# A change to a kernel

A Trainium2 kernel in Tile. Each change is traced through the code before it is run; then its result is given, and at the end why.

## The inputs

From the reference program:

~~~python
D_MODEL = 1024
BATCH = 1
SEQ = 1024
DEPTH = 2
N_MIXERS = 2
HEAD_DIM_A = 64
DIL_GROUPS = ((128, 1), (512, 4), (2048, 16))
HEADS_PER_GROUP_A = 6
N_HEADS_A = HEADS_PER_GROUP_A * len(DIL_GROUPS)
WIDTH_A = N_HEADS_A * HEAD_DIM_A
N_BUCKETS = 32
T5_MAX_DISTANCE = 1024
N_HEADS_B = 16
QK_NOPE_DIM = 64
QK_ROPE_DIM = 32
V_HEAD_DIM = 64
Q_LORA_RANK = 256
KV_LORA_RANK = 128
WIDTH_B = N_HEADS_B * V_HEAD_DIM
IN_B = Q_LORA_RANK + KV_LORA_RANK + QK_ROPE_DIM + WIDTH_B
ROPE_THETA = 10000.0
Q_BLOCK = 128
DEPTH_A = (DEPTH + N_MIXERS - 1) // N_MIXERS
DEPTH_B = DEPTH // N_MIXERS
DEEPNORM_ALPHA = (2.0 * DEPTH) ** 0.25
DEEPNORM_BETA = (8.0 * DEPTH) ** -0.25
LN_EPS = 1e-5
RMS_EPS = 1e-6
NEG_INF = -1e30
kernel_name = "hybrid_dilated_mla_encoder"
_drawn_inputs = setup_inputs
def setup_inputs(seed: int = 0) -> dict:
    key = jax.random.key(seed)
    ks = jax.random.split(key, 20)
    nrm = jax.random.normal
    D = D_MODEL
    x = nrm(ks[0], (BATCH, SEQ, D), jnp.float32)
    c = nrm(ks[1], (BATCH, D), jnp.float32)
    rel_bias = 0.2 * nrm(ks[2], (N_BUCKETS, N_HEADS_A), jnp.float32)
    ada_w = 0.5 * D ** -0.5 * nrm(ks[3], (DEPTH, D, 3 * D), jnp.float32)
    ada_b = 0.02 * nrm(ks[4], (DEPTH, 3 * D), jnp.float32)
    ln_g = 1.0 + 0.05 * nrm(ks[5], (DEPTH, D), jnp.float32)
    ln_b = 0.02 * nrm(ks[6], (DEPTH, D), jnp.float32)
    a_w_in = D ** -0.5 * nrm(ks[7], (DEPTH_A, D, 4 * WIDTH_A), jnp.float32)
    a_w_in = a_w_in.at[:, :, 2 * WIDTH_A:3 * WIDTH_A].multiply(DEEPNORM_BETA)
    a_w_out = DEEPNORM_BETA * WIDTH_A ** -0.5 * nrm(ks[8], (DEPTH_A, WIDTH_A, D), jnp.float32)
    b_w_in = D ** -0.5 * nrm(ks[9], (DEPTH_B, D, IN_B), jnp.float32)
    b_q_norm = 1.0 + 0.05 * nrm(ks[10], (DEPTH_B, Q_LORA_RANK), jnp.float32)
    b_w_uq = Q_LORA_RANK ** -0.5 * nrm(ks[11], (DEPTH_B, Q_LORA_RANK, N_HEADS_B * (QK_NOPE_DIM + QK_ROPE_DIM)), jnp.float32)
    b_kv_norm = 1.0 + 0.05 * nrm(ks[12], (DEPTH_B, KV_LORA_RANK), jnp.float32)
    b_w_ukv = KV_LORA_RANK ** -0.5 * nrm(ks[13], (DEPTH_B, KV_LORA_RANK, N_HEADS_B, QK_NOPE_DIM + V_HEAD_DIM), jnp.float32)
    b_w_ukv = b_w_ukv.at[..., QK_NOPE_DIM:].multiply(DEEPNORM_BETA).reshape(
        DEPTH_B, KV_LORA_RANK, N_HEADS_B * (QK_NOPE_DIM + V_HEAD_DIM))
    b_w_out = DEEPNORM_BETA * WIDTH_B ** -0.5 * nrm(ks[14], (DEPTH_B, WIDTH_B, D), jnp.float32)
    return {"x": x, "c": c, "rel_bias": rel_bias, "ada_w": ada_w, "ada_b": ada_b,
            "ln_g": ln_g, "ln_b": ln_b, "a_w_in": a_w_in, "a_w_out": a_w_out,
            "b_w_in": b_w_in, "b_q_norm": b_q_norm, "b_w_uq": b_w_uq, "b_kv_norm": b_kv_norm,
            "b_w_ukv": b_w_ukv, "b_w_out": b_w_out}
def setup_inputs(seed=0):
    import zlib
    import numpy as np
    out = dict(_drawn_inputs(seed))
    spreads = {}
    factors = {'c': 4.708,
     'rel_bias': 8.0,
     'ada_w': 4.559,
     'ada_b': 8.0,
     'a_w_in': 8.0,
     'a_w_out': 8.0,
     'b_w_in': 5.026,
     'b_q_norm': 8.0,
     'b_w_uq': 8.0,
     'b_kv_norm': 8.0,
     'b_w_ukv': 3.494,
     'b_w_out': 5.159}
    for name, (base, spread) in spreads.items():
        noise = np.random.default_rng([zlib.crc32(name.encode()), seed]).standard_normal(out[name].shape)
        drawn = base * np.exp(spread * noise) if base else spread * noise
        out[name] = __import__('jax').numpy.asarray(drawn.astype(out[name].dtype))
    for name, factor in factors.items():
        out[name] = (out[name] * factor).astype(out[name].dtype)
    return out
~~~

## The kernel

This version passes the check below. Parts that the changes do not touch are left out, as marked.

~~~python
import itertools
import math
import numpy as np
import concourse.bass as bass
import concourse.tile as tile
from concourse import mybir
F32 = mybir.dt.float32
F32R = mybir.dt.float32r
AF = mybir.ActivationFunctionType
ALU = mybir.AluOpType
AX = mybir.AxisListType
PSUM = bass.MemoryType.PSUM
DRAM = bass.MemoryType.DRAM
P = 128
S = 1024
D = 1024
NK = D // P
NPAIR_A = 9
NPAIR_B = 8
ALPHA = math.sqrt(2.0)
NEG = -1e30
MAX_F = 3.0e38
SHARE = (7, 5, 7, 7, 7, 7, 7, 7)
ZEROS = (10, 2, 4, 4)
AHEAD = 1.08
HALVES = (slice(0, 512), slice(512, 1024))
LAST = (slice(0, 512), slice(512, 768), slice(768, 1024))
FIXED = {mybir.EngineType.PE, mybir.EngineType.SP}
ORDERED = FIXED | {mybir.EngineType.Activation, mybir.EngineType.DVE}
def f32(ap):
    return ap.bitcast(F32)
def weave(*gens):
    live = [[g, 0.0, float(total)] for g, total in gens]
    while live:
        it = min(live, key=lambda e: e[1] / e[2])
        try:
            it[1] += next(it[0])
        except StopIteration:
            live.remove(it)
def steps(gen, n):
    for _ in itertools.islice(gen, n):
        yield 1.0
def chain(*gens):
    for g in gens:
        yield from g
class Trunk:
    def __init__(self, nc, tc, A, out):
        self.nc, self.tc, self.A, self.out = nc, tc, A, out
        self.n = 0
        self.bias = {}
    def nm(self, s):
        self.n += 1
        return f"{s}_{self.n}"
    def gt(self, dt=F32, name="g", shape=(P, 1024)):
        return self.G.tile(list(shape), dt, tag="g", name=self.nm(name))
    def ht(self, dt=F32, name="h", shape=(P, 1024)):
        return self.H.tile(list(shape), dt, tag="h", name=self.nm(name))
    def bank(self, name="b"):
        return self.PS.tile([P, 512], F32, tag="b", name=self.nm(name))
    def mm3(self, out, wh, wl, xh, xl, start, stop):
        mm = self.nc.tensor.matmul
        mm(out, wh, xh, start=start, stop=False)
        mm(out, wh, xl, start=False, stop=False)
        mm(out, wl, xh, start=False, stop=stop)
    def w_load(self, src, width=1024):
        t = self.gt(F32, "wraw")
        self.nc.sync.dma_start(t[:, :width], src)
        return t
    def w_split(self, raw, width=1024, lo_engine=None):
        h, l = self.gt(F32R, "wh"), self.gt(F32R, "wl")
        self.nc.scalar.activation(h[:, :width], raw[:, :width], AF.Copy)
        (lo_engine or self.nc.gpsimd).tensor_tensor(l[:, :width], raw[:, :width], f32(h[:, :width]), op=ALU.subtract)
        return h, l
    def run(self):
        nc, tc, A = self.nc, self.tc, self.A
        with tc.tile_pool(name="C", bufs=1) as self.C, tc.tile_pool(name="G", bufs=33) as self.G, tc.tile_pool(
            name="DR", bufs=1, space=DRAM
        ) as self.DR:
            self.PS_cm = tc.tile_pool(name="PS", bufs=8, space=PSUM)
            self.PS = self.PS_cm.__enter__()
            self.PB_cm = tc.tile_pool(name="PB", bufs=1, space=PSUM)
            with tc.tile_pool(name="KP", bufs=1) as self.KP:
# ... lines 83 to 87 left out
            with tc.manual_schedule(engines=FIXED):
                with tc.tile_pool(name="M", bufs=1) as self.M, tc.tile_pool(name="H", bufs=14) as self.H, tc.tile_pool(
                    name="BS", bufs=1
                ) as self.BS:
                    self.layer_a_gate()
                    self.b_in = self.layer_b_in()
                    self.layer_a_out()
                    for _ in self.b_in:
                        pass
                    with tc.manual_schedule(engines=ORDERED):
                        self.layer_b_attention()
                    self.layer_b_out()
                    self.PB_cm.__exit__(None, None, None)
    def consts(self):
        nc, A = self.nc, self.A
        C = self.C
        self.ident = C.tile([P, P], F32, name="ident")
        self.ones = C.tile([P, 1], F32, name="ones")
        nc.gpsimd.memset(self.ones, 1.0)
        self.ones_r = C.tile([P, P], F32R, name="ones_r")
        self.eps = C.tile([P, 2], F32, name="eps")
        nc.gpsimd.memset(self.eps[:, 0:1], 1e-5)
        nc.gpsimd.memset(self.eps[:, 1:2], 1e-6)
        self.sc = C.tile([P, NK], F32, name="sc")
        self.bcol = C.tile([P, NK, 2], F32, name="bcol")
        self.mcol = C.tile([P, NK, 2], F32, name="mcol")
        self.bcol1 = C.tile([P, 4, NK], F32, name="bcol1")
        self.mcol1 = C.tile([P, 2, NK], F32, name="mcol1")
        self.stat = [C.tile([P, 2, 6, 8], F32, name=f"stat{g}") for g in range(3)]
    def startup(self):
        nc, A, KP = self.nc, self.A, self.KP
        sync = nc.sync
        zt = self.gt(F32R, "zeros")
        nc.vector.memset(f32(zt)[:, 0:640], 0.0)
        pz = self.bank("pz")
        def zeros(n):
            for _ in range(n):
                nc.tensor.matmul(pz, zt[:, 0:P], zt[:, P : P + 512], start=True, stop=True)
# ... lines 126 to 128 left out
        def load_ada(dd):
            t = [self.gt(F32, "ada") for _ in range(2)]
            for j in range(2):
                sync.dma_start(t[j], A["ada_ss0"][dd, :, j * 1024 : (j + 1) * 1024])
            return t
        def load_x(dd, parts=(slice(0, 1024),)):
            t = self.gt(F32, "xc")
            for sl in parts:
                sync.dma_start(t[:, sl], A["xt"][dd][:, sl])
            return t
        def load_d(dd):
            adas[dd], xcs[dd] = load_ada(dd), load_x(dd)
# ... lines 141 to 157 left out
        def mod_acc(dd):
            w = [adas[dd][k // 4][:, (k % 4) * 256 : (k % 4) * 256 + 256] for k in range(8)]
            n = SHARE[dd]
            a = KP.tile([P, 256], F32, tag="ot", bufs=3, name=self.nm("acc"))
            nc.vector.tensor_scalar(a, w[0], self.sc[:, 0:1], None, op0=ALU.mult)
            for k in range(1, n):
                nc.vector.scalar_tensor_tensor(a, w[k], self.sc[:, k : k + 1], a, op0=ALU.mult, op1=ALU.add)
            accs[dd] = [(w[k], self.sc[:, k : k + 1]) for k in range(n, 8)] + [(a, self.ones)]
        def mod_sums(dd):
            parts = accs.pop(dd)
            pm = pms[dd] = self.bank("pm")
            for i, (w, x) in enumerate(parts):
                for j in range(2):
                    nc.tensor.matmul(
                        pm[:, j : j + 1], w[:, j * P : j * P + P], x, start=i == j == 0, stop=i == len(parts) - 1,
                        skip_group_check=True,
                    )
                    yield 1.0
        def mod_col(dd):
            pm = pms.pop(dd)
            for j in range(2):
                nc.scalar.activation(
                    self.mcol[:, dd, j : j + 1], pm[:, j : j + 1], AF.Identity, bias=self.bcol[:, dd, j : j + 1]
                )
        def u_hi(dd, sl=slice(0, 1024)):
            if sl.start == 0:
                self.uh[dd], self.ul[dd] = self.gt(F32R, "uh"), self.gt(F32R, "ul")
            x, shift, scale = xcs[dd], self.mcol[:, dd, 0:1], self.mcol[:, dd, 1:2]
            nc.scalar.activation(self.uh[dd][:, sl], x[:, sl], AF.Identity, bias=shift, scale=scale)
            if dd:
                nc.scalar.activation(x[:, sl], x[:, sl], AF.Identity, bias=shift, scale=scale)
            else:
                nc.vector.tensor_scalar(x[:, sl], x[:, sl], scale, shift, op0=ALU.mult, op1=ALU.add)
        def u_lo(dd, sl=slice(0, 1024)):
            nc.vector.tensor_tensor(self.ul[dd][:, sl], xcs[dd][:, sl], f32(self.uh[dd][:, sl]), op=ALU.subtract)
        def all_of(gen):
            for _ in gen:
                pass
        def in_block(dd, blocks=(0, 1, 2)):
# ... lines 197 to 210 left out
            for b, n, w, u, hf in todo:
# ... lines 212 to 217 left out
                yield 1.0
        def split(b):
            whl.append(self.w_split(raws[b], lo_engine=nc.vector))
        zeros(ZEROS[0])
# ... lines 222 to 263 left out
        for b, hf in ((0, 0), (1, 0), (0, 1), (1, 1), (2, 0), (2, 1)):
# ... lines 265 to 268 left out
    def bias_load(self):
        nc, A = self.nc, self.A
        rb = self.KP.tile([33, P], F32, name="rb")
        oh = self.KP.tile([33, 3 * 512], F32, tag="vt", bufs=1, name="oh")
        nc.sync.dma_start(oh, A["onehot"])
        nc.scalar.dma_start(self.sc, A["c"])
        nc.scalar.dma_start(rb, A["rel_bias"])
        self.bias_in = rb, oh
        self.pl = {}
        self.lines = self.KP.tile([96, 512], F32, name="lines")
        self.lines_d = [self.DR.tile([6, 512], F32, name=f"lines_d{g}") for g in range(3)]
    def bias_line(self, g, copy=True):
        rb, oh = self.bias_in
        pl = self.pl[g] = self.bank("pl")
        self.nc.tensor.matmul(pl, rb, oh[:, g * 512 : g * 512 + 512], start=True, stop=True)
        if copy:
            self.bias_copy(g)
    def bias_copy(self, g):
        rows = slice(32 * g, 32 * g + 6)
        self.nc.scalar.copy(self.lines[rows, :], self.pl.pop(g)[rows, :])
    def bias_write(self, g):
        self.nc.gpsimd.dma_start(self.lines_d[g], self.lines[32 * g : 32 * g + 6, :])
    def bias_tile(self, head):
# ... lines 292 to 295 left out
        bt = self.KP.tile([P, 3, 256], F32, tag="bias", bufs=2, name=self.nm("bias"))
# ... lines 297 to 307 left out
    def a_prefetch(self, b):
        if self.a_next <= b and self.a_next < self.A["wa"].shape[0]:
            self.a_queue[self.a_next] = self.w_load(self.A["wa"][self.a_next])
            self.a_next += 1
    def a_dest(self, p):
        g = p // 3
        d = {}
        if g < 2:
            d["qh"], d["ql"] = [self.gt(F32R, "qh") for _ in range(2)], self.gt(F32R, "ql")
            d["k"] = [self.KP.tile([P, 1152], F32R, tag=f"k{e}", bufs=2, name=self.nm("k")) for e in range(2)]
            d["vT"] = self.KP.tile([P, 1152], F32, tag="vT", bufs=1, name=self.nm("vT"))
# ... lines 319 to 322 left out
        else:
            d["q"] = self.gt(F32, "q2")
            d["k"] = self.KP.tile([P, 1152], F32, tag="k0", bufs=2, name=self.nm("k2"))
            d["vT"] = self.KP.tile([P, 1152], F32, tag="vT", bufs=1, name=self.nm("vT2"))
        return d
    def a_view(self, t, g, hf, pad):
        if g == 0:
            return t[:, pad + hf * 512 : pad + hf * 512 + 512]
        if g == 1:
            return t[:, 0:1024].rearrange("p (r j) -> p r j", r=4)[:, :, hf * 128 : hf * 128 + 128]
        return t[:, 0:1024].rearrange("p (i j) -> p i j", i=8)[:, :, hf * 64 : hf * 64 + 64]
    def a_evac(self, kind, p, d, hf, ps):
        nc = self.nc
        g = p // 3
# ... lines 337 to 362 left out
    def a_vtok(self, p, d):
# ... lines 364 to 367 left out
        d["vt"] = self.KP.tile(shape, dt, tag="vt", bufs=1, name=self.nm("vt"))
# ... lines 369 to 383 left out
    def a_proj(self, p):
        d = self.a_dst[p] = self.a_dest(p)
        for kind in "qkv":
            for hf, ps, cost in self.a_block():
                if ps is not None:
                    self.a_evac(kind, p, d, hf, ps)
                yield cost
# ... lines 391 to 397 left out
        for hf in range(2):
# ... lines 399 to 410 left out
    def a_units(self, p):
        g = p // 3
        return 4 if g < 2 else 2
    def zero_padded(self, dt):
        z = [
            [self.KP.tile([P, 256], dt, tag=f"zq{e}{i}", bufs=1, name=self.nm("zq" + "fr"[dt == F32R])) for i in range(2)]
            for e in range(2)
        ]
        for e in range(2):
            for t in z[e]:
                self.nc.gpsimd.memset(f32(t)[64 - 64 * e : 128 - 64 * e, :], 0.0)
        return z
    def a_attn(self, p):
# ... lines 424 to 431 left out
        stage = self.zq
        def staged(i):
            e, up = i // 4, i % 4
            own = slice(64 * e, 64 * e + 64)
            src = (d["ql"] if g < 2 else d["q"])[own, up * 256 : up * 256 + 256]
            nc.gpsimd.tensor_copy(stage[e][i % 2][own, :], f32(src) if g < 2 else src)
        def front(i):
# ... lines 439 to 444 left out
            sb = self.KP.tile([P, 512], F32, tag="sb", bufs=3, name=self.nm("sb"))
# ... lines 446 to 473 left out
        def middle(i):
# ... lines 475 to 479 left out
            if g == 2:
                h = self.KP.tile([P, 256], F32, tag="ot", bufs=3, name=self.nm("pt2"))
# ... lines 482 to 495 left out
        def back(i):
# ... lines 497 to 526 left out
            if up % 2 == 1:
# ... lines 528 to 540 left out
                else:
                    tmp = self.KP.tile([P, 512], F32, tag="ot", bufs=3, name=self.nm("ot"))
                    nc.scalar.copy(tmp[mine, :], po[other, :])
                    nc.vector.tensor_tensor(dst, src(po[mine, :]), src(tmp[mine, :]), op=ALU.add)
        cost = self.a_cost[g]
# ... lines 546 to 565 left out
    def layer_a_attention(self):
        nc = self.nc
        self.o = {}
        self.rows_d = self.DR.tile([2, 1, 1024], F32, name="rows_d")
        nc.vector.tensor_copy(self.ones_r, self.ones.to_broadcast([P, P]))
        self.pt0 = []
        for i in range(2):
            self.pt0.append([self.KP.tile([P, 1024], F32R, name=f"pt0{x}{i}") for x in "hl"])
# ... lines 574 to 589 left out
    def a_early_gates(self, n):
        for b in range(n):
            t = self.early[b] = self.gt(F32, "graw")
            for hf, ps, cost in self.a_block():
                if ps is not None:
                    self.nc.scalar.copy(t[:, hf * 512 : hf * 512 + 512], ps)
                yield cost
    def merge_lines(self):
        nc = self.nc
        X, Y = self.ht(F32, "X"), self.ht(F32, "Y")
        part = lambda t, i, n=1: t[0:48, i * P : (i + n) * P]
        stat_d = self.DR.tile([2, 2, 48, P], F32, name="stat_d")
        self.f_d = self.DR.tile([3, 6, 1024], F32, name="f_d")
# ... lines 603 to 624 left out
        V = nc.vector
        def got(s, g):
            t = part(X, 3 * s + g)
            return t if g == 0 else t.rearrange("p (r j) -> p j r", j=32 if g == 1 else 16)
        def put(i, g):
            t = part(Y, i)
            return t if g == 0 else t.rearrange("p (j r) -> p j r", j=32 if g == 1 else 16)
# ... lines 632 to 638 left out
        V.tensor_tensor(part(Y, 3), part(Y, 3), part(Y, 4), op=ALU.add)
        V.tensor_tensor(part(Y, 3), part(Y, 3), part(Y, 5), op=ALU.add)
# ... lines 641 to 645 left out
    def factors(self, b):
        t = self.fs[b] = self.ht(F32, "f")
        for e in range(2):
            h = 2 * (b % 3) + e
            self.nc.sync.dma_start(t[64 * e : 64 * e + 64, :], self.f_d[b // 3, h : h + 1, :].to_broadcast([64, 1024]))
    def y_block(self, b):
        nc = self.nc
        if b + 2 < NPAIR_A:
            self.factors(b + 2)
        o = self.o[b]
        nc.vector.tensor_tensor(o, o, self.fs.pop(b), op=ALU.mult)
        nc.gpsimd.tensor_tensor(o, o, self.gs.pop(b), op=ALU.mult)
    def ada_rows(self, rows, acc, slots, h, l, bank, row_tile):
        nc, A = self.nc, self.A
        jobs = [(r, hf, k) for r in rows for hf in range(2) for k in range(8)]
        def load(s):
            if s < len(jobs):
                r, hf, k = jobs[s]
                nc.sync.dma_start(slots[s % 3], A["ada_row"][r, k, :, hf * 512 : hf * 512 + 512])
        load(0)
        load(1)
        for s, (r, hf, k) in enumerate(jobs):
# ... lines 668 to 697 left out
    def ada_first(self):
        t = [self.KP.tile([P, 1152], F32, tag="k1", bufs=2, name=self.nm("ada")) for _ in range(2)]
        slots = [t[0][:, 512:1024], t[1][:, 0:512], t[1][:, 512:1024]]
        h, l = self.pt0[0][0][:, 0:512], self.pt0[0][1][:, 0:512]
        row = lambda: self.KP.tile([P, 512], F32, tag="ot", bufs=3, name=self.nm("row"))
        return self.ada_rows(range(3), t[0][:, 0:512], slots, h, l, self.bank, row)
    def ada_last(self):
        t = [self.gt(F32, "ada") for _ in range(3)]
        hl = self.gt(F32R, "adhl")
        slots = [t[1][:, 0:512], t[1][:, 512:1024], t[2][:, 0:512]]
        return self.ada_rows(
            (3,), t[0][:, 0:512], slots, hl[:, 0:512], hl[:, 512:1024], self.mbank, lambda: t[0][:, 512:1024]
        )
    def ada_row(self, r):
        t = self.ht(F32, "row")
        self.nc.sync.dma_start(t, self.rows_d[r].to_broadcast([P, 1024]))
        return t
    def ln_row(self, i):
        t = self.ht(F32, "lnrow")
        self.nc.sync.dma_start(t, self.A["ln"][i : i + 1, :].to_broadcast([P, 1024]))
        return t
    def layer_a_gate(self):
        nc, A = self.nc, self.A
# ... lines 721 to 736 left out
    def layer_a_out(self):
        nc, A = self.nc, self.A
        n = NPAIR_A
        self.u1, self.active, self.waiting, self.pumped = {}, [], [], 0
        self.xn_d = self.DR.tile([8, P, 1024], F32, name="xn_d")
        raws, hl, yts, xr = {}, {}, {}, {}
        self.modulation_cols()
        def fetch(w):
            if w < 2 * n:
                raws[w] = self.w_load(A["wo_a"][w % n])
        def prep(w):
            sw, b = divmod(w, n)
            hl[w] = self.w_split(raws.pop(w), lo_engine=nc.vector if sw else nc.gpsimd)
            yt = yts[w] = self.gt(F32R, "yt")
            src = self.o[b][:, sw * 512 : sw * 512 + 512]
            nc.scalar.activation(yt[:, 0:512], src, AF.Copy)
            nc.vector.tensor_tensor(yt[:, 512:1024], src, f32(yt[:, 0:512]), op=ALU.subtract)
        def residual(t):
            xr[t] = self.gt(F32, "xr")
            nc.sync.dma_start(xr[t], A["x"][t * P : t * P + P, :])
        def product(w, i):
            h, l = hl[w]
            yt = yts[w]
            ts = slice(i * P, i * P + P)
            tl = slice(512 + i * P, 512 + i * P + P)
            for hf in range(2):
                ns = slice(hf * 512, hf * 512 + 512)
                self.mm3(ps[i][hf], yt[:, ts], yt[:, tl], h[:, ns], l[:, ns], w % n == 0, w % n == n - 1)
        def gated(i, t):
            z = self.gt(F32, "z")
            for hf in range(2):
                ns = slice(hf * 512, hf * 512 + 512)
                nc.vector.tensor_tensor(z[:, ns], ps[i][hf], gate[:, ns], op=ALU.mult)
            self.waiting.append(self.a_norm(t, z, xr.pop(t)))
        fetch(0)
        fetch(1)
        prep(0)
        gate = self.ada_row(0)
        ps = self.a_banks()
# ... lines 776 to 785 left out
        ps = self.a_banks()
# ... lines 787 to 812 left out
    def a_banks(self):
        return [[self.bank("po") for _ in range(2)] for _ in range(4)]
    def modulation_cols(self):
        V = self.nc.vector
        sh, sc = self.mcol1[:, 0, :], self.mcol1[:, 1, :]
        g, b = self.bcol1[:, 2, :], self.bcol1[:, 3, :]
        V.tensor_scalar(sc, sc, 1.0, None, op0=ALU.add)
        V.tensor_tensor(b, b, sc, op=ALU.mult)
        V.tensor_tensor(sh, b, sh, op=ALU.add)
        V.tensor_tensor(sc, g, sc, op=ALU.mult)
    def pump(self, n=1):
        for _ in range(n):
            self.pumped += 1
            if self.waiting and self.pumped % 2 == 1:
                self.active.append(self.waiting.pop(0))
            for g in list(self.active):
                if next(g, None) is None:
                    self.active.remove(g)
    def norm_stages(self, z, other, a, eps):
        nc = self.nc
        mv = self.M.tile([P, 6], F32, tag="mv", bufs=5, name=self.nm("mv"))
# ... lines 834 to 844 left out
    def a_norm(self, i, z, xr):
        nc = self.nc
        yield from self.norm_stages(z, xr, ALPHA, self.eps[:, 0:1])
        nc.gpsimd.dma_start(self.xn_d[i], z)
        self.u1[i] = z
    def b_lat_weights(self, j):
        if j == 0:
            self.wl = []
        nc = self.nc
        raw = self.ht(F32, "wlraw")
        nc.sync.dma_start(raw[:, 0:832], self.A["wlat"][:, j * 832 : j * 832 + 832])
        h, l = self.ht(F32R, "wlh"), self.ht(F32R, "wll")
        nc.scalar.activation(h[:, 0:832], raw[:, 0:832], AF.Copy)
        nc.gpsimd.tensor_tensor(l[:, 0:832], raw[:, 0:832], f32(h[:, 0:832]), op=ALU.subtract)
        self.wl.append((h, l))
    def layer_b_in(self):
        nc, A = self.nc, self.A
        wl = self.wl
        nb = self.M.tile([P, 512], F32, tag="rden", bufs=2, name="normb")[:, 0:384]
        nc.sync.dma_start(nb, A["bnorm"].to_broadcast([P, 384]))
        nc.vector.tensor_scalar(nb[:, 0:256], nb[:, 0:256], 96.0**-0.5, None, op0=ALU.mult)
        ktab = self.M.tile([P, 512], F32, tag="rden", bufs=2, name="ktab")
        ktab = ktab[:, 0:256].rearrange("p (i a c) -> p i a c", i=8, a=2)
        nc.sync.dma_start(ktab, A["ktab"])
        U = [[(self.gt(F32R, "u1h"), self.gt(F32R, "u1l")) for _ in range(2)] for _ in range(4)]
        self.lat = [(self.gt(F32R, "lath"), self.gt(F32R, "latl")) for _ in range(3)]
        self.kb = [[self.ht(F32R, "kb") for _ in range(2)] for _ in range(2)]
        self.kr = self.M.tile([P, 512], F32R, name="kr")
# ... lines 873 to 892 left out
        def latents(i):
# ... lines 894 to 900 left out
            ss = self.M.tile([P, 4], F32, tag="ss", bufs=2, name=self.nm("ss"))
            tmp = self.M.tile([P, 64], F32, tag="krt", bufs=1, name=self.nm("krt"))
# ... lines 903 to 921 left out
        def latents_t(i):
# ... lines 923 to 927 left out
            for h, l, rows, j in dst:
                src = pt[rows, j * P : j * P + P]
                nc.scalar.copy(h, src)
                nc.vector.tensor_tensor(l, src, f32(h), op=ALU.subtract)
            sl = slice((i % 4) * P, (i % 4) * P + P)
            for rows in ((slice(0, P),) if i < 4 else (slice(32, 64), slice(96, 128))):
                nc.scalar.copy(self.kr[rows, sl], pt[rows, 3 * P : 4 * P])
            nc.vector.tensor_tensor(
                self.kb[0][1][64:96, c : c + P], pt[32:64, 3 * P : 4 * P], f32(self.kr[32:64, sl]), op=ALU.subtract
            )
        transposes(0, (0, 1))
# ... lines 939 to 954 left out
        latents_t(6)
        self.wu, self.wv, self.q, self.gT, self.rope_d = {}, {}, {}, [], {}
        def gate(b, hf, bank):
            if hf == 0:
                self.gT.append(self.gt(F32, "gT"))
            h, l = ready[b]
            ps = bank("pg")
            for kb in range(NK):
                ks = slice(kb * P, kb * P + P)
                uh, ul = (t[:, (kb % 2) * 512 : (kb % 2) * 512 + 512] for t in U[kb // 2][hf])
                self.mm3(ps, h[:, ks], l[:, ks], uh, ul, kb == 0, kb == NK - 1)
                if 2 <= b <= 4 and kb % 2:
                    next(gate1, None)
                yield 648.0
            nc.scalar.activation(self.gT[b][:, hf * 512 : hf * 512 + 512], ps, AF.Silu)
        gate1 = None
        for b in range(8):
            if b + 2 < 8:
                gq[b + 2] = self.bw_load(b + 2)
            first = gate(b, 0, self.bank if b < 2 else self.mbank)
            if b < 7:
                for _ in first:
                    pass
            else:
                weave((first, 5184.0), (self.b_turn_first(), 2600.0))
            if b == 0:
                latents_t(7)
            if b + 1 < 8:
                ready[b + 1] = self.bw_split(gq.pop(b + 1))
            if b < 6:
                for _ in gate(b, 1, self.bank if b < 2 else self.mbank):
                    pass
            if b == 1:
                self.PS_cm.__exit__(None, None, None)
                self.PB = self.PB_cm.__enter__()
            if b == 0:
                self.kb.append([self.ht(F32R, "kb") for _ in range(2)])
                self.b_rope_rows()
            if b == 1:
                gate1 = self.ada_last()
            if b == 2:
                self.wuraw = {}
                self.b_wload(0)
                self.b_weights(0)
                self.b_tab()
        for _ in gate1:
            pass
        weave((chain(gate(6, 1, self.mbank), gate(7, 1, self.mbank)), 10368.0), (self.b_qk_first(), 4500.0))
    def bw_load(self, b):
        t = self.ht(F32, "wgraw")
        self.nc.sync.dma_start(t, self.A["wg_b"][b])
        return t
    def bw_split(self, raw):
        h, l = self.ht(F32R, "wgh"), self.ht(F32R, "wgl")
        self.nc.scalar.activation(h, raw, AF.Copy)
        self.nc.gpsimd.tensor_tensor(l, raw, f32(h), op=ALU.subtract)
        return h, l
    def b_wload(self, p):
        if p >= NPAIR_B:
            return
        A, BS = self.A, self.BS
        raw = BS.tile([P, 640], F32, tag="wuraw", bufs=1, name=self.nm("wuraw"))
        n = 384 if p % 2 else 640
        self.nc.sync.dma_start(raw[:, 0:n], A["wu_o" if p % 2 else "wu_e"][p // 2])
        rv = None
        if p % 2 == 0:
            rv = BS.tile([P, 256], F32, tag="wvraw", bufs=1, name=self.nm("wvraw"))
            self.nc.sync.dma_start(rv, A["wv"][p // 2])
        self.wuraw[p] = raw, rv, n
    def b_weights(self, p):
        nc, BS = self.nc, self.BS
        raw, rv, n = self.wuraw.pop(p)
        h = BS.tile([P, 640], F32R, tag="wuh", bufs=1, name=self.nm("wuh"))
        l = BS.tile([P, 640], F32R, tag="wul", bufs=1, name=self.nm("wul"))
        nc.scalar.activation(h[:, 0:n], raw[:, 0:n], AF.Copy)
        nc.gpsimd.tensor_tensor(l[:, 0:n], raw[:, 0:n], f32(h[:, 0:n]), op=ALU.subtract)
        self.wu[p] = (h, l)
        if rv is not None:
            h = BS.tile([P, 256], F32R, tag="wvh", bufs=1, name=self.nm("wvh"))
            l = BS.tile([P, 256], F32R, tag="wvl", bufs=1, name=self.nm("wvl"))
            nc.scalar.activation(h, rv, AF.Copy)
            nc.gpsimd.tensor_tensor(l, rv, f32(h), op=ALU.subtract)
            self.wv[p // 2] = (h, l)
        self.b_wload(p + 1)
    def b_v(self, quad, j):
        nc = self.nc
        h, l = self.wv[quad]
        if j == 0:
            self.vq[quad] = []
        elif j == 3:
            self.wv.pop(quad)
        ch, cl = self.lat[2]
        ps = self.mbank()
        for n in range(2):
            ts = slice((2 * j + n) * P, (2 * j + n) * P + P)
            self.mm3(ps[:, n * 256 : n * 256 + 256], ch[:, ts], cl[:, ts], h, l, True, True)
        def split():
            t = self.gt(F32R, "vq")
            self.vq[quad].append(t)
            t = t.rearrange("p (a q c) -> p a q c", a=4, c=64)
            src = ps.rearrange("p (a e c) -> p a e c", a=4, e=2)
            hi, lo = t[:, :, 0:4:3, :], t[:, :, 1:3, :]
            nc.scalar.copy(hi, src)
            nc.vector.tensor_tensor(lo, src, f32(hi), op=ALU.subtract)
        return split
    def b_rope_rows(self):
        dma, first = self.nc.gpsimd.dma_start, self.kb[0][1]
        for j in range(2):
            dma(first[96:128, j * 512 : j * 512 + 512], self.kr[32 * j : 32 * j + 32, :])
        for n in (1, 2):
            dma(self.kb[n][1][64:128, :], first[64:128, :])
    def b_product(self, w, c, sl):
        h, l = w
        ps = self.mbank()
        for kb in range(2):
            ws = slice(c + kb * P, c + kb * P + P)
            self.mm3(ps, h[:, ws], l[:, ws], self.lat[kb][0][:, sl], self.lat[kb][1][:, sl], kb == 0, kb == 1)
        return ps
    def b_tab(self):
        self.cs = self.ht(F32, "cs")
        self.nc.sync.dma_start(self.cs, self.A["qtab"])
    def b_rope_store(self, rd, ab, sl, engine):
        nc = self.nc
        hl = self.ht(F32R, "rope")
        nc.scalar.activation(hl[:, 0:512], ab[:, 0:512], AF.Copy)
        engine.tensor_tensor(hl[:, 512:1024], ab[:, 0:512], f32(hl[:, 0:512]), op=ALU.subtract)
        for a in range(2):
            for x in range(2):
                nc.sync.dma_start(rd[:, x, a, :, sl], f32(hl[64 * a : 64 * a + 64, x * 512 : x * 512 + 512]))
    def b_rope_rows_d(self, p):
        rd = self.rope_d[p] = self.rope_d[p + 1] = self.DR.tile([4, 2, 2, 16, 1024], F32, name=f"rope_d{p}")
        return rd
    def b_turn_first(self):
        V = self.nc.vector
        rd = self.b_rope_rows_d(0)
        for hf in range(2):
            sl = slice(hf * 512, hf * 512 + 512)
            ps = self.b_product(self.wu[0], 384, sl)
            yield 1300.0
            ab = self.ht(F32, "ab")
            cos, sin = self.cs[0:64, sl], self.cs[64:128, sl]
            for a in range(2):
                x, y = slice(64 * a, 64 * a + 64), slice(64 - 64 * a, 128 - 64 * a)
                V.tensor_tensor(ab[x, 0:512], ps[x, :], cos, op=ALU.mult)
                V.tensor_tensor(ab[y, 512:1024], ps[x, :], sin, op=ALU.mult)
            yield 0.0
            for rows, op in ((slice(0, 64), ALU.subtract), (slice(64, 128), ALU.add)):
                V.tensor_tensor(ab[rows, 0:512], ab[rows, 0:512], ab[rows, 512:1024], op=op)
            yield 0.0
            self.b_rope_store(rd, ab, sl, V)
    def b_tabs(self):
        self.tabs = [self.gt(F32, "tab") for _ in range(2)]
        for i, t in enumerate(self.tabs):
            for a in range(2):
                self.nc.sync.dma_start(t[64 * a : 64 * a + 64, :], self.A["qtab"][64 * i : 64 * i + 64, :])
    def b_turn(self, p, hf):
        nc = self.nc
        if hf == 0:
            self.b_rope_rows_d(p)
        sl = slice(hf * 512, hf * 512 + 512)
        ps = self.b_product(self.wu[p], 384, sl)
        ab = []
        def turn():
            t = self.ht(F32, "ab")
            for i in range(2):
                nc.vector.tensor_tensor(t[:, i * 512 : i * 512 + 512], ps, self.tabs[i][:, sl], op=ALU.mult)
            if hf:
                self.tabs = None
            w = self.ht(F32, "absw")
            for a in range(2):
                nc.sync.dma_start(w[64 * a : 64 * a + 64, 0:512], t[64 - 64 * a : 128 - 64 * a, 512:1024])
            for rows, op in ((slice(0, 64), ALU.subtract), (slice(64, 128), ALU.add)):
                nc.gpsimd.tensor_tensor(t[rows, 0:512], t[rows, 0:512], w[rows, 0:512], op=op)
            ab.append(t)
        def store():
            self.b_rope_store(self.rope_d[p], ab.pop(), sl, nc.gpsimd)
        return turn, store
    def b_heads(self, p):
        self.heads = [(self.gt(F32R, "q"), self.gt(F32R, "q"), self.kb[(2 * p + e) % 3]) for e in range(2)]
    def b_rotary(self, p):
        nc = self.nc
        third = (self.ht if p else self.gt)(F32R, "q3")
        rd = self.rope_d.pop(p)
        for e, (qa, qb, k) in enumerate(self.heads):
            rows = rd[2 * (p % 2) + e]
            nc.sync.dma_start(f32(qb[64:128, :]), rows.rearrange("x a c t -> (x a c) t"))
            q3 = third[:, e * 512 : e * 512 + 512]
            for g in range(4):
                src = rows[0].rearrange("a c (i z t) -> (a c) i z t", z=2, t=P)[:, :, g // 2, :]
                nc.sync.dma_start(f32(q3[32 * g : 32 * g + 32, :]).rearrange("p (i t) -> p i t", t=P), src)
            self.q[2 * p + e] = (qa, qb, q3)
    def b_qk(self, p, kind, hf):
        nc = self.nc
        w = h, l = self.wu[p]
        sl = slice(hf * 512, hf * 512 + 512)
        heads = self.heads
        up, down = slice(0, 64), slice(64, 128)
        if kind == "q":
            ps = self.b_product(w, 0, sl)
            places = [(((qa, up), (qb, up)), ((qa, down),)) for qa, qb, k in heads]
        else:
            ps = self.mbank()
            ch, cl = self.lat[2]
            self.mm3(ps, h[:, 256:384], l[:, 256:384], ch[:, sl], cl[:, sl], True, True)
            places = [(((k[0], up), (k[0], down)), ((k[1], up),)) for qa, qb, k in heads]
        def staged():
            hl = self.ht(F32R, "hl")
            nc.scalar.copy(hl[:, 0:512], ps)
            nc.vector.tensor_tensor(hl[:, 512:1024], ps, f32(hl[:, 0:512]), op=ALU.subtract)
            for x in range(2):
                for e in range(2):
                    src = f32(hl[64 * e : 64 * e + 64, x * 512 : x * 512 + 512])
                    for t, rows in places[e][x]:
                        nc.sync.dma_start(f32(t[rows, sl]), src)
        def direct():
            for e in range(2):
                src = ps[64 * e : 64 * e + 64, :]
                for t, rows in places[e][0]:
                    nc.scalar.copy(t[rows, sl], src)
            for e in range(2):
                (t, rows), = places[e][1]
                h, hr = places[e][0][0]
                nc.vector.tensor_tensor(t[rows, sl], ps[64 * e : 64 * e + 64, :], f32(h[hr, sl]), op=ALU.subtract)
        return staged if p else direct
    def b_qk_first(self):
        self.b_heads(0)
        self.b_rotary(0)
        for hf in range(2):
            for kind, cost in (("q", 1300.0), ("k", 650.0)):
                split = self.b_qk(0, kind, hf)
                yield cost
                split()
                yield 0.0
    def mbank(self, name="m"):
        return self.PB.tile([P, 512], F32, tag="t", bufs=4, name=self.nm(name))
    def layer_b_attention(self):
        nc = self.nc
        st, dens, rden = {}, {}, {}
        den_d = self.DR.tile([32, 512], F32, name="den_d")
        def full(w, a):
            hd, t = w // 4, 2 * (w % 4)
            (qa, qb, q3), k = self.q[hd], self.kb[hd % 3]
            ts = slice((t + a) * P, (t + a) * P + P)
            for n, (q, kk) in enumerate(((qa, k[0]), (qb, k[1]))):
                for j in range(2):
                    ks = slice(j * 512, j * 512 + 512)
                    nc.tensor.matmul(sc[w][a][:, ks], q[:, ts], kk[:, ks], start=n == a == 0, stop=n == a == 1)
            if a and w % 4 == 3:
                self.q.pop(hd)
        def small(w):
            hd, t = w // 4, w % 4
            q3 = self.q[hd][2]
            for g in range(4):
                rows = slice(32 * g, 32 * g + 32)
                ks = slice((g % 2) * 512, (g % 2) * 512 + 512)
                nc.tensor.matmul(
                    sc[w][g // 2][:, ks], q3[rows, t * P : t * P + P], self.kr[rows, :],
                    start=g >= 2, stop=g < 2, tile_position=(32 * g, 0),
                )
        def maximum(w, a):
            m = mx[w, a] = self.M.tile([P, 4], F32, tag="mb", bufs=4, name=self.nm("mb"))
            nc.vector.tensor_reduce(m[:, 0:1], sc[w][a], axis=AX.X, op=ALU.max, negate=True)
        def expo(w, a):
            hd, t = w // 4, 2 * (w % 4) + a
            if t == 0:
                dens[hd] = self.M.tile([P, 8], F32, tag="den", bufs=3, name=self.nm("den"))
            pr = prs[w, a] = self.ht(F32, "pr")
            nc.scalar.activation(
                pr, sc[w][a], AF.Exp, bias=mx.pop((w, a))[:, 0:1], accum_out=dens[hd][:, t : t + 1]
            )
            if a:
                sc.pop(w)
        def reciprocal(w):
            d = dens[w // 4][:, 2 * (w % 4) - 2 : 2 * (w % 4) + 2]
            nc.vector.reciprocal(d, d)
        def turned(w, a):
            pr = prs.pop((w, a))
            tb[w, a] = []
            for j in range(2):
                t = self.mbank("t")
                for c in range(4):
                    kt = 4 * j + c
                    nc.tensor.transpose(t[:, c * P : c * P + P], pr[:, kt * P : kt * P + P], self.ident)
                tb[w, a].append(t)
        def part(w, a, j, x):
            return pts[w][j][x].rearrange("p (k q) -> p k q", k=4)[:, :, a * P : a * P + P]
        def high(w, a):
            if a == 0:
                pts[w] = [(self.gt(F32R, "pth"), self.gt(F32R, "ptl")) for _ in range(2)]
            for j in range(2):
                nc.scalar.copy(part(w, a, j, 0), tb[w, a][j].rearrange("p (k q) -> p k q", k=4))
        def low(w, a):
            for j, t in enumerate(tb.pop((w, a))):
                src = t.rearrange("p (k q) -> p k q", k=4)
                nc.vector.tensor_tensor(part(w, a, j, 1), src, f32(part(w, a, j, 0)), op=ALU.subtract)
# ... lines 1250 to 1262 left out
        def spread(v, bank):
            hd = v // 2
            t = rden[v] = self.M.tile([P, 512], F32, tag="rden", bufs=2, name=self.nm("rden"))
            mine, other = slice(64 * (hd % 2), 64 * (hd % 2) + 64), 64 - 64 * (hd % 2)
            rows = t[other : other + 4, 0:P]
            nc.scalar.copy(rows, bank[0:4, 256:384])
            nc.sync.dma_start(den_d[v].rearrange("(a b) -> a b", b=P), rows)
            nc.sync.dma_start(t[mine, :], den_d[v : v + 1, :].to_broadcast([64, 512]))
        def output(w):
            hd, t0 = w // 4, (w % 4) * 256
            e, po = hd % 2, ob.pop(w)
            mine, other = slice(64 * e, 64 * e + 64), slice(64 - 64 * e, 128 - 64 * e)
            g = self.gT[hd // 2][mine, t0 : t0 + 256]
            w3 = self.ht(F32, "osum")
            nc.scalar.copy(w3[mine, 0:256], po[other, 0:256])
            if w % 2:
                spread(w // 2, po)
            nc.vector.tensor_tensor(w3[mine, 256:512], po[mine, 0:256], w3[mine, 0:256], op=ALU.add)
            nc.gpsimd.tensor_tensor(g, w3[mine, 256:512], g, op=ALU.mult)
        def normalise(v):
            hd = v // 2
            mine = slice(64 * (hd % 2), 64 * (hd % 2) + 64)
            g = self.gT[hd // 2][mine, v % 2 * 512 : v % 2 * 512 + 512]
            nc.gpsimd.tensor_tensor(g, g, rden.pop(v)[mine, :], op=ALU.mult)
# ... lines 1287 to 1290 left out
        for w in range(nw + 2):
            p, r = divmod(w, 8)
            now, old = w < nw, 1 <= w <= nw
            more = p + 1 < NPAIR_B
            if now:
                sc[w] = [self.PB.tile([P, 1024], F32, tag="s", bufs=2, name=self.nm("s")) for _ in range(2)]
# ... lines 1297 to 1309 left out
                full(w, 1)
                maximum(w, 1)
            if old:
                turned(w - 1, 1)
                high(w - 1, 1)
                low(w - 1, 1)
            splits = []
            if p % 2 == 0 and now and r < 2:
                splits += [self.b_v(p // 2, j) for j in (range(4) if w == 0 else () if w == 1 else (2 * r, 2 * r + 1))]
            if more and r == 3:
                self.b_heads(p + 1)
            if more and 3 <= r <= 6:
                splits.append(self.b_qk(p + 1, "kqkq"[r - 3], (r - 3) // 2))
            if more and p % 2 and r in (0, 2):
                turn, store = self.b_turn(p + 1, r // 2)
                splits.append(turn)
                rot.append((w + 1, store))
            late = splits.pop() if w >= 8 and r == 1 and p % 2 == 0 and splits else None
            for f in splits[:2]:
                f()
            if now:
                expo(w, 1)
            for f in splits[2:]:
                f()
            if more and r == 6:
                self.b_rotary(p + 1)
            if w >= 2:
                values(w - 2)
                output(w - 2)
            if late:
                late()
            while rot and rot[0][0] <= w:
                rot.pop(0)[1]()
            if w == 0:
                self.b_weights(1)
            if r == 7 and p + 2 < NPAIR_B:
                self.b_weights(p + 2)
                if p % 2 == 0:
                    self.b_tabs()
            if p == 7:
                if r < 4:
                    self.b_wo_load(r)
                if 1 <= r <= 4:
                    self.b_wo_split(r - 1, nc.gpsimd)
                if r >= 5:
# ... lines 1355 to 1362 left out
            if w == nw + 1:
                self.b_out_blocks(1, range(4))
            if w >= 5 and w % 2:
                normalise((w - 5) // 2)
        self.b_last = lambda: normalise(31)
    def b_wo_load(self, b):
        raw = self.woraw[b] = self.ht(F32, "woraw")
        self.nc.sync.dma_start(raw, self.A["wo_b"][b])
    def b_wo_split(self, b, lo_engine):
        self.wo[b] = self.w_split(self.woraw.pop(b), lo_engine=lo_engine)
    def b_yt(self, b, hf):
        nc = self.nc
        src = self.gT[b][:, hf * 512 : hf * 512 + 512]
        y = self.yt[b, hf] = self.gt(F32R, "ytb")
        nc.scalar.activation(y[:, 0:512], src, AF.Copy)
        nc.vector.tensor_tensor(y[:, 512:1024], src, f32(y[:, 0:512]), op=ALU.subtract)
    def b_out_blocks(self, i, blocks, pieces=HALVES):
        if i not in self.po:
            if i < 7:
                self.po[i] = self.PB.tile([P, 1024], F32, tag="s", bufs=2, name=self.nm("po"))
            else:
                self.po[i] = [self.mbank("po") for _ in LAST]
        ts = slice((i % 4) * P, (i % 4) * P + P)
        tl = slice(512 + ts.start, 512 + ts.stop)
# ... lines 1387 to 1392 left out
    def b_rows(self):
        self.row_gate = self.ada_row(1)
        self.row_g = self.ln_row(0)
        self.xs = {0: self.b_x(0)}
    def b_x(self, i):
        t = self.ht(F32, "x1")
        self.nc.sync.dma_start(t, self.xn_d[i])
        return t
    def layer_b_out(self):
# ... lines 1402 to 1405 left out
        gate, rg, xs = self.row_gate, self.row_g, self.xs
# ... lines 1407 to 1409 left out
        def x1(i):
            if i not in xs:
                xs[i] = self.b_x(i)
            t = xs[i]
            nc.gpsimd.tensor_tensor(t, t, rg, op=ALU.mult)
            nc.gpsimd.tensor_tensor(t, t, rb, op=ALU.add)
        def finish(i):
            z, x = self.ht(F32, "zb"), xs.pop(i)
            mv = self.M.tile([P, 6], F32, tag="mv", bufs=5, name=self.nm("mv"))
# ... lines 1419 to 1428 left out
        def last(i):
            z, w = self.ht(F32, "zb"), self.ht(F32, "xnb")
            mv = self.M.tile([P, 12], F32, name="mvl")
            c, mean = mv[:, 3:4], mv[:, 4:5]
            x = xs.pop(i)
            def square(n, ns):
                nc.scalar.activation(x[:, ns], z[:, ns], AF.Square, bias=c, accum_out=mv[:, n : n + 1])
# ... lines 1436 to 1484 left out
        for _ in active:
            pass
        for _ in end:
# ... lines 1488 to 1503 left out
def _arrays(inputs):
    c = np.ascontiguousarray
    I = {k: np.asarray(v) for k, v in inputs.items()}
# ... lines 1507 to 1547 left out
def kernel(**inputs):
    import concourse.bacc as bacc
    from concourse.bass_utils import run_bass_kernel_spmd
    nc = bacc.Bacc("TRN2", target_bir_lowering=False, num_devices=1)
    arrays = _arrays(inputs)
    A = {k: nc.dram_tensor(k, v.shape, mybir.dt.from_np(v.dtype), kind="ExternalInput").ap() for k, v in arrays.items()}
    out = nc.dram_tensor("out", (S, D), F32, kind="ExternalOutput").ap()
    with tile.TileContext(nc, schedule_with_timeline_sim=True) as tc:
        Trunk(nc, tc, A, out).run()
    r = run_bass_kernel_spmd(nc, [arrays], core_ids=[0])
    return r.results[0]["out"].reshape(1, S, D)
~~~

## The check

Each version is built for the chip and then run in the instruction-level simulator with its race detector on. The run must end, and the outputs must be finite and agree with the reference within bounds. A version can fail by a data race, a semaphore race, a deadlock, NaN or inf, wrong values, a read of memory that it has not written, or a refusal by the build. The simulator fills memory that was never written with NaN and refuses most reads of bytes that still belong to an earlier tile. Tile gives a tile its slot at its first write; tiles of one tag take their slots in the order in which the code first writes them, while other ready work may be reordered; a deadlock over slots is found when the kernel is built. The race detector takes semaphore waits and drains, with what follows from them, as order. Queue order serves between TensorE's matmuls and transposes, except in the row-tile case below; on another engine it does not order a compute instruction's write after an earlier compute instruction's read, whatever the distance. It also counts as data races, when nothing orders them, two engines on one PSUM bank and 32-partition quadrant, reads included; two matmuls from different row tiles of one tiling mode into one bank and quadrant; and two Pool instructions in which different Q7 cores both read or both write the same 16 partitions, the cores being counted from each operand's start partition. A wait on an engine's compute instruction covers its earlier compute instructions. Most reads of SBUF or PSUM bytes last written under another tensor's name are refused, padding included.

## Change 1, to the kernel above

~~~diff
--- before.py
+++ after.py
@@ -96,7 +96,7 @@
                         pass
                     with tc.manual_schedule(engines=ORDERED):
                         self.layer_b_attention()
-                    self.layer_b_out()
+                        self.layer_b_out()
                     self.PB_cm.__exit__(None, None, None)
     def consts(self):
         nc, A = self.nc, self.A
@@ -972,7 +972,7 @@
             if b + 2 < 8:
                 gq[b + 2] = self.bw_load(b + 2)
             first = gate(b, 0, self.bank if b < 2 else self.mbank)
-            if b < 7:
+            if b != 6:
                 for _ in first:
                     pass
             else:
@@ -993,13 +993,14 @@
             if b == 1:
                 gate1 = self.ada_last()
             if b == 2:
-                self.wuraw = {}
+                self.wuraw, self.wvraw = {}, {}
                 self.b_wload(0)
                 self.b_weights(0)
+                self.b_vweights(0)
                 self.b_tab()
         for _ in gate1:
             pass
-        weave((chain(gate(6, 1, self.mbank), gate(7, 1, self.mbank)), 10368.0), (self.b_qk_first(), 4500.0))
+        weave((chain(gate(6, 1, self.mbank), gate(7, 1, self.mbank)), 10368.0), (self.b_qk_first(), 4000.0))
     def bw_load(self, b):
         t = self.ht(F32, "wgraw")
         self.nc.sync.dma_start(t, self.A["wg_b"][b])
@@ -1030,12 +1031,16 @@
         nc.gpsimd.tensor_tensor(l[:, 0:n], raw[:, 0:n], f32(h[:, 0:n]), op=ALU.subtract)
         self.wu[p] = (h, l)
         if rv is not None:
-            h = BS.tile([P, 256], F32R, tag="wvh", bufs=1, name=self.nm("wvh"))
-            l = BS.tile([P, 256], F32R, tag="wvl", bufs=1, name=self.nm("wvl"))
-            nc.scalar.activation(h, rv, AF.Copy)
-            nc.gpsimd.tensor_tensor(l, rv, f32(h), op=ALU.subtract)
-            self.wv[p // 2] = (h, l)
+            self.wvraw[p // 2] = rv
         self.b_wload(p + 1)
+    def b_vweights(self, quad):
+        nc, BS = self.nc, self.BS
+        rv = self.wvraw.pop(quad)
+        h = BS.tile([P, 256], F32R, tag="wvh", bufs=1, name=self.nm("wvh"))
+        l = BS.tile([P, 256], F32R, tag="wvl", bufs=1, name=self.nm("wvl"))
+        nc.scalar.activation(h, rv, AF.Copy)
+        nc.gpsimd.tensor_tensor(l, rv, f32(h), op=ALU.subtract)
+        self.wv[quad] = (h, l)
     def b_v(self, quad, j):
         nc = self.nc
         h, l = self.wv[quad]
@@ -1102,11 +1107,14 @@
                 V.tensor_tensor(ab[rows, 0:512], ab[rows, 0:512], ab[rows, 512:1024], op=op)
             yield 0.0
             self.b_rope_store(rd, ab, sl, V)
-    def b_tabs(self):
-        self.tabs = [self.gt(F32, "tab") for _ in range(2)]
-        for i, t in enumerate(self.tabs):
+    def b_tabs(self, hf):
+        t = self.tabs[hf] = self.gt(F32, "tab")
+        for i in range(2):
             for a in range(2):
-                self.nc.sync.dma_start(t[64 * a : 64 * a + 64, :], self.A["qtab"][64 * i : 64 * i + 64, :])
+                self.nc.sync.dma_start(
+                    t[64 * a : 64 * a + 64, i * 512 : i * 512 + 512],
+                    self.A["qtab"][64 * i : 64 * i + 64, hf * 512 : hf * 512 + 512],
+                )
     def b_turn(self, p, hf):
         nc = self.nc
         if hf == 0:
@@ -1115,12 +1123,11 @@
         ps = self.b_product(self.wu[p], 384, sl)
         ab = []
         def turn():
-            t = self.ht(F32, "ab")
+            t, tab = self.ht(F32, "ab"), self.tabs.pop(hf)
             for i in range(2):
-                nc.vector.tensor_tensor(t[:, i * 512 : i * 512 + 512], ps, self.tabs[i][:, sl], op=ALU.mult)
-            if hf:
-                self.tabs = None
-            w = self.ht(F32, "absw")
+                part = slice(i * 512, i * 512 + 512)
+                nc.vector.tensor_tensor(t[:, part], ps, tab[:, part], op=ALU.mult)
+            w = self.gt(F32, "absw")
             for a in range(2):
                 nc.sync.dma_start(w[64 * a : 64 * a + 64, 0:512], t[64 - 64 * a : 128 - 64 * a, 512:1024])
             for rows, op in ((slice(0, 64), ALU.subtract), (slice(64, 128), ALU.add)):
@@ -1179,12 +1186,11 @@
     def b_qk_first(self):
         self.b_heads(0)
         self.b_rotary(0)
-        for hf in range(2):
-            for kind, cost in (("q", 1300.0), ("k", 650.0)):
-                split = self.b_qk(0, kind, hf)
-                yield cost
-                split()
-                yield 0.0
+        for kind, hf, cost in (("k", 0, 650.0), ("k", 1, 650.0), ("q", 0, 1300.0)):
+            split = self.b_qk(0, kind, hf)
+            yield cost
+            split()
+            yield 0.0
     def mbank(self, name="m"):
         return self.PB.tile([P, 512], F32, tag="t", bufs=4, name=self.nm(name))
     def layer_b_attention(self):
@@ -1313,15 +1319,22 @@
                 turned(w - 1, 1)
                 high(w - 1, 1)
                 low(w - 1, 1)
+            if r == 7 and p % 2 == 0 and p + 2 < NPAIR_B:
+                self.tabs = {}
+                self.b_tabs(0)
+            if r == 0 and p % 2 and more:
+                self.b_tabs(1)
             splits = []
             if p % 2 == 0 and now and r < 2:
                 splits += [self.b_v(p // 2, j) for j in (range(4) if w == 0 else () if w == 1 else (2 * r, 2 * r + 1))]
+            if w == 1:
+                splits.append(self.b_qk(0, "q", 1))
             if more and r == 3:
                 self.b_heads(p + 1)
             if more and 3 <= r <= 6:
                 splits.append(self.b_qk(p + 1, "kqkq"[r - 3], (r - 3) // 2))
-            if more and p % 2 and r in (0, 2):
-                turn, store = self.b_turn(p + 1, r // 2)
+            if more and p % 2 and r in (1, 2):
+                turn, store = self.b_turn(p + 1, r - 1)
                 splits.append(turn)
                 rot.append((w + 1, store))
             late = splits.pop() if w >= 8 and r == 1 and p % 2 == 0 and splits else None
@@ -1344,8 +1357,8 @@
                 self.b_weights(1)
             if r == 7 and p + 2 < NPAIR_B:
                 self.b_weights(p + 2)
-                if p % 2 == 0:
-                    self.b_tabs()
+            if r == 5 and p % 2 and more:
+                self.b_vweights((p + 1) // 2)
             if p == 7:
                 if r < 4:
                     self.b_wo_load(r)
~~~

### Trace

1. Hunks in order.
- `run`: `self.layer_b_out()` moves inside `manual_schedule(engines=ORDERED)`, so ACT and DVE keep code order there.
- `layer_b_in`: `b != 6` puts `b_turn_first` beside gate(6,0) instead of gate(7,0). This touches H slots and tag "t" banks.
- At b == 2: a new dict `wvraw` and a call `b_vweights(0)`. The weave weight becomes 4000.
- `b_weights`/`b_vweights`: the wvh/wvl split leaves `b_weights`, and the raw tile waits in `wvraw`.
- `b_tabs(hf)`: one G tile per half, holding cos in columns 0:512 and sin in 512:1024.
- `b_turn`: pops its tab, and `absw` moves from H to G.
- `b_qk_first`: order k0, k1, q0. Query half 1 is gone from here.
- `layer_b_attention`: `b_tabs(0)` at even p, r 7; `b_tabs(1)` at odd p, r 0; `b_qk(0, "q", 1)` at w == 1; turns at r 1 and 2; `b_vweights` at odd p, r 5.

2. Does the earlier `b_turn_first` find its operands? It reads `self.wu[0]` and `self.cs`, both made at b == 2. H slots at b = 6: kb holds 6, ready[6] 2, raw 7 holds 1, and cs 1, which is 10. Two ab and two rope tiles bring it to 14, equal to `bufs=14`. ready[7] then needs 2, after ab and rope tiles are freed by their DVE ops and SP stores, which need nothing of ready[7]. That order has no cycle in it.

3. Value weights. `b_weights(0)` stores `wvraw[0] = rv`, and `b_vweights(0)` pops it on the next line. `b_wload(2)` comes from `b_weights(1)` at w = 0, and its wvraw slot was freed by the split of quad 0. `b_weights(2)` at w = 7 stores wvraw[1]. `b_vweights(1)` at w = 13 (p 1, r 5) pops it, before `b_v(1, ...)` at w = 16. The next wvraw load comes from `b_weights(3)` at w = 15, after that pop. Keys and slots agree.

4. Tabs. At w = 7, `self.tabs = {}` and half 0 is loaded; at w = 8 half 1. Turns run at w = 9 (`r - 1` = 0) and w = 10 (half 1). Tile rows 64a:64a+64 take qtab rows 64i, columns hf*512, which are the elements that `self.tabs[i][:, sl]` gave. For p = 7 `more` is false, and p = 6 fails `p + 2 < NPAIR_B`. The last set loads at p = 4 and p = 5. The values are unchanged.

5. Is query half 1 written before its reader? `full(w, a)` reads tokens (2*(w%4)+a)*128. Thus w = 0 and 1 use tokens 0..511, and w = 2 first uses 512. The split at w = 1 precedes that in code. `self.heads` still belongs to pair 0 there, since `b_heads(1)` comes at w = 3. `b_qk(0, ...)` returns `direct`, which writes qa up and down and qb up for columns 512:1024. Data placement is right.

6. Which weights does that product read, and how long must they live? `ps = self.b_product(w, 0, sl)` with `w = h, l = self.wu[p]`, p = 0, reads the wuh_0 and wul_0 tiles at w = 1. But at the tail of w = 0:
`if w == 0: self.b_weights(1)`
allocates `BS.tile([P, 640], F32R, tag="wuh", bufs=1, ...)` and writes it with `nc.scalar.activation(h[:, 0:n], raw[:, 0:n], AF.Copy)`. One slot serves the tag. The new tile needs the release of wuh_0, and the release follows all readers, including the PE product of w = 1. In the old code the last reader of wu[0] ran in `layer_b_in`, before this write. Python still finds `self.wu[0]`, so no key error hides this.

7. Is that a mere delay or a cycle? ACT is in ORDERED, so nothing later on ACT in code order can pass this activation. PE is fixed too. PE work of w = 1 ahead of the product:
- `full(1, 1)` needs the score slots (tag "s", 2 bufs), freed by expo(0,0) and expo(0,1), which precede `b_weights(1)` on ACT. It proceeds.
- Tag "t" has `bufs=4`. At w = 0 four `b_v` banks are used, and their splits all run within w = 0 (`late` needs w >= 8), before `b_weights(1)`. They become free.
- `turned(0, 1)` takes two "t" banks at w = 1, `for j in range(2): t = self.mbank("t")`.
- The a = 0 call of `turned` is in lines 1297 to 1309, left out. The printed tail holds no such call outside the p == 7 part, `high` makes `pts[w]` only at a == 0, and `high(w - 1, 1)` needs that. So an a = 0 call lies in that part of each trip and takes two more banks.
- The product of `b_qk(0, "q", 1)` then takes a fifth bank of w = 1.

8. The fifth bank needs an earlier "t" bank of w = 1 released. Each is read by `high`, `nc.scalar.copy(part(...), tb[w, a][j]...)`, on ACT. Those copies stand after `b_weights(1)` in ACT's order. The loop is:
- ACT: activation into wuh_1 waits for the release of wuh_0.
- The release waits for the PE product at w = 1.
- The product waits for a "t" bank.
- The bank waits for a `high` copy on ACT, behind the activation.
Could the scheduler lift the copy? Not under `manual_schedule(engines=ORDERED)`. Could PE lift the product above `turned`? PE is in FIXED. The cycle stands on every schedule.

9. Does another pair have it? `b_weights(p+2)` runs at r 7; readers of wu[p+1] are b_qk at r 3..6 and turns at r 1, 2 of the same p. Those end before it, so only the moved query product is affected.

10. Remaining: `absw` takes a G slot, tag "g" of 33, whose live total depends on hidden lines. `layer_b_out` under ORDERED rests on largely hidden bodies. Neither can be closed from the print, and both would come after the cycle of step 8.

11. Weighing. Tabs, value weights and the earlier rotation trace clean. The moved `b_qk(0, "q", 1)` keeps the single-buffered wuh_0 alive past the write of its successor, with ACT and PE both in code order and four "t" banks already taken. The forecast is a slot deadlock found at build. The one soft spot is the hidden place of the a = 0 transposes.

Verdict before the run: it deadlocks (chance of passing: 4 in 100).

### Result

The version deadlocked.

~~~text
DeadlockException: Deadlock detected!
Tile wuraw_981_6779 (needed by I-6780, InstDMACopy from kernel.py::1019) is waiting for a slot of tag 'wuraw' of pool 'BS' (bufs=1); all of that tag's slots are held by wuraw_918_6293.
Tile wuh_979_6775 (needed by I-6777, InstActivation from kernel.py::1030) is waiting for a slot of tag 'wuh' of pool 'BS' (bufs=1); all of that tag's slots are held by wuh_916_6289.
Tile m_996_6835 (needed by I-6836, InstMatmult from kernel.py::62) is waiting for a slot of tag 't' of pool 'PB' (bufs=4); all of that tag's slots are held by t_985_6793, t_986_6798, t_994_6821, t_995_6826.
If the tiles on a line above must be live at the same time, raise bufs= for their tag or give some of them another tag.
  line 1568, in kernel: with tile.TileContext(nc, schedule_with_timeline_sim=True) as tc:
~~~

## Trying a fix

Steps 6 to 8 found it: wuh_979 waits for wuh_916, which the product into m_996 still reads, and that product waits for a "t" bank; wuraw_981 queues behind. The repair must write pair 1's weights after that product, before r == 3 reads them.

~~~diff
--- before.py
+++ after.py
@@ -1354,5 +1354,5 @@
             while rot and rot[0][0] <= w:
                 rot.pop(0)[1]()
-            if w == 0:
+            if w == 1:
                 self.b_weights(1)
             if r == 7 and p + 2 < NPAIR_B:
~~~

At the tail of w = 1 the product from wuh_0 and its split already stand in code, so the ACT write waits only on earlier PE work and the `high` copies precede it. The first reader of wu[1] is `b_qk(1, ...)` at w = 3, and `b_wload(2)` still precedes w = 7. The remaining risk is a second slot cycle that the first hid: `absw` and two tabs in tag "g", or `layer_b_out` under ORDERED, whose bodies are largely left out. Chance of passing: 77 in 100.

The patched version passed the check.

The run confirms that moving `self.b_weights(1)` to the end of w = 1 cures the fault; the patched version was not run on a chip. The moved query half stays. Given up is a trip of lead for the weights of pair 1 and the load for pair 2. The end of w = 2 also precedes the first reader at w = 3, but was not tried. That the weights must be written after the product holds while tags "wuh" and "wul" have one slot each and the `high` copies that free the product's bank stand behind that write on ACT; the message also names a higher `bufs=`, which was not tried. The ACT write waits on more than PE work: it also needs the raw load of pair 1 and the Pool subtraction that reads wuh_0, both earlier in code. The other hunks passed together, so none is proven alone.

## Why change 1 failed

The rule that decides the case comes from the check's statement of slots and the build's message: a new tile of a full tag waits for the release of an old one, and a ring closed by such waits, here together with kept engine order, is found when the kernel is built. `ORDERED` and `FIXED` forbid the reordering that could open this ring. In the kernel before the change, `b_qk_first` finished both query halves inside `layer_b_in`, ahead of `b_weights(1)`.

On a chip. The build stops while the instructions are being ordered, so no program exists and nothing reaches a chip.

The trace in hindsight. The forecast was right, and steps 6 to 8 decided it. The message shows the slots and their holders; the ACT order follows from the code.

Step 7 inferred the unseen `turned` call for a = 0 from `high`; the four holders of tag "t" fit that. It also placed `expo(0, 0)`, whose call is not printed, ahead of `b_weights(1)`, so step 11 is wrong to name only one soft spot; PE stood at the product into m_996, past `full(1, 1)`, which fits that placing. The doubts of step 10, `absw` in G and `layer_b_out` under ORDERED, remain in the patched version, which passed, so neither fails the check there. The trace did not foresee the "wuraw" line, which only follows from the stalled activation.

To carry over. When a reader of a tile is moved later, check whether a tile that needs the same slot is written before it in code order, and whether anything the reader needs, such as its own bank, comes only from work queued behind that write on an engine held to code order.
